# A change to a kernel

A Trainium2 kernel in raw Bass. Each change is traced through the code before it is run; then its result is given, and at the end why.

## The inputs

From the reference program:

~~~python
D_MODEL = 1024
BATCH = 1
SEQ = 256
DEPTH = 1
N_MEM = 256
MIX_WIDTH = D_MODEL
ML_HEADS = 4
ML_WIDTH = MIX_WIDTH // 2
ML_HEAD_DIM = ML_WIDTH // ML_HEADS
ML_CHUNK = 64
ML_CONV = 4
SWA_HEAD_DIM = 64
SWA_WIDTH = MIX_WIDTH - ML_WIDTH
SWA_HEADS = SWA_WIDTH // SWA_HEAD_DIM
SWA_KV_HEADS = SWA_HEADS // 4
SWA_GROUP = SWA_HEADS // SWA_KV_HEADS
SWA_KV_WIDTH = SWA_KV_HEADS * SWA_HEAD_DIM
WINDOW = 128
BLOCK = 128
REL_BUCKETS = 32
REL_MAX_DIST = 128
XA_HEADS = 4
XA_HEAD_DIM = D_MODEL // XA_HEADS
D_FF = 256 * ((8 * D_MODEL // 3 + 255) // 256)
FFN_CONV = 3
ALPHA = (2.0 * DEPTH) ** 0.25
BETA = (8.0 * DEPTH) ** -0.25
EPS = 1e-5
IN_SPLITS = (2 * ML_WIDTH, 3 * ML_WIDTH, 4 * ML_WIDTH, 4 * ML_WIDTH + ML_HEADS, 4 * ML_WIDTH + 2 * ML_HEADS, 4 * ML_WIDTH + 2 * ML_HEADS + SWA_WIDTH, 4 * ML_WIDTH + 2 * ML_HEADS + SWA_WIDTH + SWA_KV_WIDTH)
N_IN = IN_SPLITS[-1] + SWA_KV_WIDTH
f32 = jnp.float32
SC_WIDTH = D_MODEL // 4
SC_GROUPS = 4
SC_KERNEL = 3
def setup_inputs(seed=0):
    out = dict(first_inputs(seed))
    for name, value in second_inputs(seed + 1).items():
        if name != "x":
            out[name + "_2"] = value
    return out
def setup_inputs(seed=0):
    import zlib
    import numpy as np
    out = dict(_drawn_inputs(seed))
    spreads = {}
    factors = {'ml_conv_b': 8.0,
     'ml_i_bias': 42.468,
     'ml_norm_g': 4.99,
     'swa_sinks': 8.0,
     'ffn_conv_b': 5.156,
     'ssm_conv_b_2': 8.0,
     'ssm_d_2': 4.127,
     'ssm_norm_w_2': 5.217}
    for name, (base, spread) in spreads.items():
        noise = np.random.default_rng([zlib.crc32(name.encode()), seed]).standard_normal(out[name].shape)
        drawn = base * np.exp(spread * noise) if base else spread * noise
        out[name] = __import__('jax').numpy.asarray(drawn.astype(out[name].dtype))
    for name, factor in factors.items():
        out[name] = (out[name] * factor).astype(out[name].dtype)
    return out
~~~

## The kernel

This version passes the check below. Parts that the changes do not touch are left out, as marked.

~~~python
from contextlib import ExitStack
import numpy as np
import concourse.bass as bass
from concourse import mybir
F32 = mybir.dt.float32
F32R = mybir.dt.float32r
ALU = mybir.AluOpType
MUL, ADD, SUB, MAX, MIN = ALU.mult, ALU.add, ALU.subtract, ALU.max, ALU.min
ACT = mybir.ActivationFunctionType
AX = mybir.AxisListType.X
T = 256
ALPHA = 2.0 ** 0.25
LN_EPS = 1e-5
RMS_EPS = 1e-6
# ... lines 15 to 22 left out
    at = 0
# ... lines 24 to 33 left out
CON = {"ident": 0, "mneg": 128, "mstrict": 256, "tri": 384, "ones": 512, "o128": 640, "o256": 768,
# ... lines 35 to 37 left out
    def __init__(self, sem, step=1):
        self.sem, self.step, self.n, self.count, self.known = sem, step, 0, {}, False
    def up(self, *keys):
        self.n += self.step
        for key in keys:
            self.mark(key)
        return self.sem, self.step
# ... lines 45 to 48 left out
    def at(self, key):
        return self, self.count[key] if self.known else 0
# ... lines 51 to 55 left out
    def wait_ge(self, *ats):
        most = {}
        for signal, n in ats:
            most[signal] = max(n, most.get(signal, 0))
        for signal, n in most.items():
            if n > self.seen.get(signal, 0):
                self.seen[signal] = n
                self.e.wait_ge(signal.sem, n)
# ... lines 64 to 71 left out
    def get(self, name, bank, hold=False):
        while self.i % len(self.aps) in self.held:
            self.i += 1
        j = self.i % len(self.aps)
        self.i += 1
        before, self.user[j] = self.user[j], name
        bank[name] = self.aps[j]
        if hold:
            self.held.add(j)
        return self.aps[j], before
# ... lines 82 to 85 left out
        self.name, self.hi, self.lo = name, hi, lo
# ... lines 87 to 90 left out
def weight_plan(A):
# ... lines 92 to 101 left out
    def add(key, w, c0, kt, mod=0, spread=False):
        for k0 in range(0, kt, HALF):
            n = min(HALF, kt - k0)
            plan.append(((key, k0), plain(w, c0, k0, n), n, True))
            if spread and mod:
                add_mod(1)
                mod -= 1
        add_mod(mod)
    def add2(key, w, c0, key1, w1, c1, kt=8, mod=0):
        for k0 in range(0, kt, HALF):
# ... lines 112 to 114 left out
    def add_wide(key, w, c0, kt, mod=0):
        for k0 in range(0, kt, 2):
            part = (slice(0, 128), slice(0, 2), slice(0, 512),
                    w[k0 * 128:(k0 + 2) * 128, c0:c0 + 512].rearrange("(k p) c -> p k c", p=128))
            plan.append(((key, k0), [part], 2, "wide"))
        add_mod(mod)
# ... lines 121 to 127 left out
        for k0 in (0, 4):
# ... lines 129 to 133 left out
    for k0 in (0, 4):
# ... lines 135 to 163 left out
        add((n, 2), w2, P2[n], 8, mod=int(n[0] in "sz"))
# ... lines 165 to 169 left out
    for c in range(4):
        add(("yb", c), A["w_sb_out"], 256 * c, 2)
        if c < 2:
            add(("gl", 10 + c), w2, 2824 + 256 * (10 + c), 8)
    for c in range(4):
        add(("yc", c), A["w_ssm_out"], 256 * c, 4)
    add2(("wo", 0), A["w_o"], 0, ("wo", 1), A["w_o"], 256)
    for c in (2, 3):
        add(("wo", c), A["w_o"], 256 * c, 8)
    assert mods[0] >= 40, mods
    add2(("fi", 0), A["w_ffn_in"], 0, ("fi", 11), A["w_ffn_in"], 2816)
# ... lines 181 to 188 stand in the diff
        self.plan, self.slot, self.split = plan, slot, split
        self.next = self.used = 0
        self.open = [False] * NHL
# ... lines 192 to 217 left out
    def units_g(self, keys, kt, step=HALF):
        for k0 in range(0, kt, step):
# ... lines 220 to 224 left out
    def unit_g(self, key, kt, step=HALF):
        yield from self.units_g([key], kt, step)
    def units(self, keys, kt, step=HALF):
        run(self.units_g(keys, kt, step))
    def unit(self, key, kt, step=HALF):
        run(self.units_g([key], kt, step))
def run(g):
    for _ in g:
        pass
# ... lines 234 to 242 left out
def wide2(ap):
    return ap.rearrange("p (b t) -> p b t", t=T)
def over(ap, n):
    return ap.unsqueeze(1).to_broadcast([128, n, T])
UNITS = ((0, 1), (1, 1), (2, 2), (4, 2), (6, 2))
def build(nc, A, out):
    with ExitStack() as ctx:
# ... lines 250 to 253 left out
        def dma_in(name):
            return Signal(sem(name), 16)
# ... lines 256 to 260 left out
        X = sb("X", 2048)[:, :].rearrange("p (k t) -> p k t", t=T)
# ... lines 262 to 265 left out
        HIH = sb("HIH", 22 * TE, F32R)[:, :].rearrange("p (k t) -> p k t", t=TE)[:, :, 0:T]
        HIL = sb("HIL", 22 * TE, F32R)[:, :].rearrange("p (k t) -> p k t", t=TE)[:, :, 0:T]
        SQ = sb("SQ", 1024)[:, :].rearrange("p (a n) -> p a n", a=2)
        st = sb("st", 4 * T)[:, :].rearrange("p (a t) -> p a t", t=T)
        FA_N = 60 * 256
        FA = sb("FA", FA_N)
# ... lines 272 to 277 stand in the diff
        dve = Signal(sem("vector_done"))
        w_hi = Signal(sem("weight_high_half"))
        w_lo = Signal(sem("weight_low_half"))
        raw_in = [dma_in(f"raw{i}_loaded") for i in range(NRAW)]
        x_in = [dma_in(f"x{i}_loaded") for i in range(4)]
# ... lines 283 to 291 stand in the diff
        def fat(a, n):
            return fa(a, n).rearrange("p (k t) -> p k t", t=T)
        def fah(a):
            return fa(a, 3).rearrange("p (h n) -> p h n", h=2)
        def fam(a, n):
            return fa(a, n).rearrange("p (m c) -> p m c", m=2)
        def C(name, n=128, p=128):
            return con[0:p, CON[name]:CON[name] + n]
# ... lines 300 to 302 left out
        ones1, o1024 = con[:, CON["ones"]:CON["ones"] + 1], con[:, CON["o1024"]:CON["o1024"] + 1]
# ... lines 304 to 310 left out
        PT = [fa(a, 6).rearrange("p (x j q) -> p x j q", x=3, j=4) for a in (52, 22)]
        QC, OCF = fat(16, 8), fat(32, 8)
        PX = fa(24, 4).rearrange("p (s n m) -> p s n m", s=2, n=2)
        PY = fa(28, 4).rearrange("p (s m q) -> p s m q", s=2, m=2)
        GA, GB = [fat(16 + 2 * i, 2) for i in range(NG)], [fat(22 + 2 * i, 2) for i in range(NG)]
        A1, A2, QGA, QGT, HB, HF = fa(28, 1), fa(29, 1), fat(30, 2), fat(32, 2), fat(34, 8), fat(42, 4)
        Z, Q2, K2, V2, XS, BCT, XD = fat(0, 4), fat(4, 2), fat(6, 2), fam(8, 2), fat(10, 4), fat(14, 2), fam(16, 4)
        SCB, SCC, AR0, GLS = fat(20, 2), fat(22, 2), fah(20), fat(24, 16)
        ZT, LK, LM, GLC, CBS = fah(40), fah(43), fah(46), fat(49, 8), fa(57, 2)[:, 0:384]
# ... lines 320 to 325 stand in the diff
        SX = SMALL[:, 40:168]
        DC = [SMALL[:, 128 + 4 * i:132 + 4 * i] for i in range(2)]
        VR = [SMALL[:, 136 + 4 * i:140 + 4 * i] for i in range(2)]
        EC = SMALL[:, 152:160].rearrange("p (h m) -> p h m", m=2)
        MOD = SMALL[:, 168:424]
        GM = MOD[:, 72:104]
        FR = SMALL[:, 328:424]
        GG, BG, G2, GBN, CST = FR[:, 0:8], FR[:, 8:16], FR[:, 16:24], FR[:, 24:32], FR[:, 32:35]
        MV = FR[:, 36:42].rearrange("p (k j) -> p k j", j=3)
# ... lines 335 to 340 stand in the diff
        ac8, nac8, dt8 = ROWS[4][0:8, :], ROWS[5][0:8, :], ROWS[0][0:8, :]
        y3 = CH[:, 0:10].rearrange("p (m j) -> p m j", j=5)
        r3, r3b, s3 = CH[:, 12:14], CH[:, 14:16], CH[:, 16:18]
        ym = CH[:, 0:6].rearrange("p (j m) -> p j m", m=2)
        sm0, rm, rm2, pm = (CH[:, 8 + 2 * i:10 + 2 * i] for i in range(4))
        MNEG2 = C("mneg").unsqueeze(1).to_broadcast([128, 2, 128])
        MS2 = C("mstrict").unsqueeze(1).to_broadcast([128, 2, 128])
        xin, x1, x2, h2, mg, oc = (Inp(n, INH, INL) for n in ("xin", "x1", "x2", "h2", "mg", "oc"))
        xg = Inp("xg", INHX, INLX)
        mem, hid, hd = (Inp(n, HIH, HIL) for n in ("mem", "hid", "hd"))
        mix, h1 = (Inp(n, HIH[:, 8:16, :], HIL[:, 8:16, :]) for n in ("mix", "h1"))
# ... lines 352 to 355 left out
        chunk = {p[0]: i for i, p in enumerate(plan)}
# ... lines 357 to 365 left out
        def weight(i):
            key, _, n, kind = plan[i]
# ... lines 368 to 373 left out
        for (key, k0), _, n, kind in plan:
# ... lines 375 to 387 left out
        def part(i, k):
            return i if i else (0, k // 2)
        bank = {}
        def copied(name):
            if name is None:
                return act, 0
            return act.at(("out", name)) if ("out", name) in act.count else dve.at(("out", name))
        def tensor(e):
            w = Engine(e)
            lin, att = Banks(ps[0:3]), Banks(ps[3:8])
            def mul(o, l, r, start=True, stop=True):
                return e.matmul(o, l, r, start=start, stop=stop, skip_group_check=True)
            def three(o, lh, ll, rh, rl, first, last, low=(), weight_low=()):
                mul(o, lh, rh, start=first, stop=False)
                w.wait_ge(*weight_low)
                mul(o, ll, rh, start=False, stop=False)
                w.wait_ge(*low)
                return mul(o, lh, rl, start=False, stop=last)
            def columns(p):
                return [(p[:, 0:256], None, slice(0, 128)), (p[:, 256:512], None, slice(128, 256))]
            def halves(x, k):
                if x is mem:
                    i = chunk[("mem", 0), k // HALF * HALF]
                    return w_hi.at(i), w_lo.at(i)
                return act.at((x.name, "hi", k)), dve.at((x.name, "lo", k))
            def units_g(keys, kt, x, outs=columns):
                bs = [lin.get(("unit", key), bank) for key in keys]
                oo = [outs(b) for b, _ in bs]
                for _, before in bs:
                    w.wait_ge(copied(before))
                for k0 in range(0, kt, HALF):
                    n = min(HALF, kt - k0)
                    for k in range(n):
                        kk = k0 + k
                        for key, parts in zip(keys, oo):
                            i = chunk[key, k0]
                            hi, lo = weight(i)
                            hx, lx = halves(x, kk)
                            w.wait_ge(w_hi.at(part(i, k)), hx)
                            if parts[0][1] is not None:
                                w.wait_ge(w_lo.at(i), lx)
                            for j, (o, m, cs) in enumerate(parts):
                                first, last = kk == 0 and j == 0, kk == kt - 1
                                if m is None:
                                    t = three(o, hi[:, k, cs], lo[:, k, cs], x.hi[:, kk, :], x.lo[:, kk, :], first, last, [lx],
                                              [w_lo.at(part(i, k))])
                                else:
                                    tk = slice(m * 128, m * 128 + 128)
                                    t = three(o, x.hi[:, kk, tk], x.lo[:, kk, tk], hi[:, k, cs], lo[:, k, cs], first, last)
                            if kk == kt - 1:
                                t.then_inc(*mm.up(("unit", key)))
                            elif k == n - 1:
                                t.then_inc(*mm.up(("read", i)))
                    if k0 + HALF < kt:
# ... lines 442 to 467 stand in the diff
                for kk in range(8):
                    k0 = kk // HALF * HALF
                    for key, pair in zip(keys, bs):
                        i = chunk[key, k0]
                        hi, lo = weight(i)
                        w.wait_ge(w_hi.at(i), w_lo.at(i), act.at((x.name, "hi", kk)))
                        for j, (b, before) in enumerate(pair):
                            if kk == 0:
                                w.wait_ge(copied(before))
                            cs = slice(128 * j, 128 * j + 128)
# ... lines 478 to 481 left out
                            elif j == 1 and kk == k0 + HALF - 1:
                                t.then_inc(*mm.up(("read", i)))
# ... lines 484 to 488 left out
            def spread(o, v, key):
                w.wait_ge(con_in.at(0))
# ... lines 491 to 493 left out
            def column(o, v, m, ones, first=False, last=False):
                return mul(o, v[:, m * 128:(m + 1) * 128], ones, start=first, stop=last)
# ... lines 496 to 499 left out
            for c in range(4):
                unit(("qk", c), 8, xin)
                if c == 1:
                    b, before = att.get("bias", bank)
                    w.wait_ge(buckets_in.at(0), vec_in.at(0), copied(before))
# ... lines 505 to 547 left out
            def mlstm(hp):
# ... lines 549 to 575 left out
                for h in range(2):
                    cs = slice((h0 + h) * 128, (h0 + h + 1) * 128)
# ... lines 578 to 591 left out
                t.then_inc(*mm.up(("var", hp)))
                yield from across(("rv", hp), DN)
                yield 1
            def swa(g):
                P = slice(64 * g, 64 * g + 64)
                b, before = att.get(("l0", g), bank)
                w.wait_ge(copied(before), dve.at("sq"), dve.at("skv"))
# ... lines 599 to 601 left out
                for jj in range(2):
                    b, before = att.get(("l1", g, jj), bank)
                    w.wait_ge(copied(before))
# ... lines 605 to 611 left out
                for x in range(3):
                    b, before = att.get(("pt", g, x), bank)
                    w.wait_ge(copied(before), dve.at(("probs", g)))
# ... lines 615 to 618 left out
                w.wait_ge(act.at(("out", ("pt", g, 2))), *[copied(before) for _, before in bo])
# ... lines 620 to 624 left out
            mm.mark("before windows")
            bo = [att.get(("ao", n), bank, hold=True) for n in range(2)]
            rotate([swa(0), swa(1)], fill)
# ... lines 628 to 646 stand in the diff
                        t = column(b[:, 2 + m:3 + m], SQ[:, 1, i * T:(i + 1) * T], m, o1024, last=i == 1)
                t.then_inc(*mm.up((name, "sums")))
            def spread_bank(name, v):
                b, before = att.get(name, bank)
# ... lines 651 to 657 stand in the diff
                unit(("wout", c), 8, mix)
            mm.mark("x1 free")
            layer_norm("n1")
            mm.mark("before cross attention")
            run(units_g([("xq", 0), ("xq", 1)], 8, x1))
            unit(("xq", 2), 8, x1)
            unit(("xq", 3), 8, x1)
            mm.mark("oc free")
            for i in range(6):
                if i < 4:
                    b, before = att.get(("lx", i), bank)
                    w.wait_ge(copied(before), dve.at(("QC", i)), act.at("KV"))
# ... lines 670 to 673 left out
                    t.then_inc(*mm.up(("lx", i)))
                if 1 <= i < 5:
                    h = i - 1
                    b, before = att.get(("px", h), bank)
                    w.wait_ge(copied(before), dve.at(("PX", h)))
# ... lines 679 to 683 left out
                if i >= 2:
                    h = i - 2
                    b, before = att.get(("ox", h), bank)
                    w.wait_ge(copied(before), act.at(("out", ("px", h))))
# ... lines 688 to 785 left out
            def sbreak():
                for hp in range(2):
# ... lines 788 to 807 left out
                    for h in range(2):
                        P = slice(64 * h, 64 * h + 64)
                        cs = slice(hp * 128 + 64 * h, hp * 128 + 64 * h + 64)
# ... lines 811 to 828 left out
            def ssm_pair(g, hp, AR, n):
# ... lines 830 to 838 left out
                for h in range(2):
                    P = slice(64 * h, 64 * h + 64)
                    cs = slice((h0 + h) * 64, (h0 + h) * 64 + 64)
# ... lines 842 to 874 left out
            w.wait_ge(copied(beforeq), copied(befores), con_in.at(0), dve.at("mix q 2"), dve.at("mix d"))
# ... lines 876 to 889 left out
            for m in range(2):
                for i in range(2):
                    column(Ys[:, 1, m:m + 1], EB[:, i, :], m, o1024, last=i == 1)
            w.wait_ge(act.at("mix f 3"))
            for m in range(2):
                for i in range(2):
                    t = column(Ys[:, 2, m:m + 1], FB[:, i, :], m, o1024, last=i == 1)
            t.then_inc(*mm.up("mix y"))
            spread_bank("mix r", rm)
            spread_bank("mix r2", rm2)
            mm.mark("hd free")
# ... lines 901 to 911 stand in the diff
                key, _, n, kind = plan[i]
                if kind is None:
                    return
                src, hi = weight_raw(i)[:, 0:n, :], weight(i)[0]
                w.wait_ge(raw_in[i % NRAW].at(i), slot_read(i) if kind else (mm, 0))
                if i == 0:
                    for j in range(2):
                        e.activation(hi[:, 2 * j:2 * j + 2, :], src[:, 2 * j:2 * j + 2, :], ACT.Copy).then_inc(*w_hi.up((0, j), 0))
                    return
                if kind == "pairs":
                    for j in range(2):
                        sv = src.rearrange("p k (g j d) -> p k g j d", g=2, j=2)[:, :, :, j, :]
                        hv = hi[:, :, 128 * j:128 * j + 128].rearrange("p k (g d) -> p k g d", g=2)
                        e.activation(hv, sv, ACT.Copy).then_inc(*w_hi.up((i, j), i))
                else:
                    e.activation(hi, src, ACT.Copy).then_inc(*w_hi.up(i))
            ahead = Ahead(plan, slot, split)
            def put(x, k, n, src):
                e.activation(x.hi[:, k:k + n, :], src, ACT.Copy).then_inc(*act.up(*x.his(k, n)))
# ... lines 931 to 934 left out
            def preload(fn):
                w.wait_ge(con_in.at(0))
                e.activation(SN[0:1, 11:12], con[0:1, CON["ones"]:CON["ones"] + 1], fn).then_inc(*act.up())
            xT = A["xT"].rearrange("(k p) t -> p k t", p=128)
            for i in range(4):
                e.dma_start(X[:, 2 * i:2 * i + 2, :], xT[:, 2 * i:2 * i + 2, :]).then_inc(*x_in[i].up(0))
# ... lines 941 to 1053 left out
            def square(name, c, src, at, free):
                w.wait_ge(at, free)
                e.activation(wide2(SQ[:, int(c > 0), :]), src, ACT.Square).then_inc(*act.up((name, "sq", c)))
# ... lines 1057 to 1136 left out
            for c in range(4):
                ahead.unit(("down", c), 22)
                xc = X[:, 2 * c:2 * c + 2, :]
# ... lines 1140 to 1304 left out
            for c in range(4):
                if c > 1:
                    ahead.unit(("wo", c), 8)
                b, m2 = bank["unit", ("wo", c)], MO[:, 2 * c:2 * c + 2, :]
                w.wait_ge(mm.at(("unit", ("wo", c))), dve.at(("mix q", c - 1)) if c in (2, 3) else mm.at("n3 sums"))
                e.activation(wide2(SQ[:, int(c > 0), :]), wide2(b), ACT.Square).then_inc(*act.up(("mix q", c), *(["mix q 3"] if c == 3 else [])))
                for i in range(2):
                    k = 2 * c + i
                    w.wait_ge(mm.at(("unit", ("wo", c))), dve.at("mod 2"), *before)
                    e.activation(MO[:, k, :], b[:, i * T:(i + 1) * T], ACT.Copy, scale=GM[:, 16 + k:17 + k]).then_inc(
                        *act.up(*([("out", ("unit", ("wo", c)))] if i else [])))
                w.wait_ge(act.last(), *([dve.at(("mix f", c - 1))] if c > 1 else []), *before)
                e.activation(FB if c else FS, m2, ACT.Square).then_inc(*act.up(("mix f", c), *(["mix f 3"] if c == 3 else [])))
# ... lines 1318 to 1320 left out
            e.activation(sm0, sm0, ACT.Sqrt).then_inc(*act.up("mix deviation"))
            w.wait_ge(dve.at("mix square mean"))
            e.activation(pm, pm, ACT.Sqrt).then_inc(*act.up("mix root"))
            def scaled(k, n):
                for i in range(k, k + n):
                    w.wait_ge(dve.at(("h2 scaled", k)), dve.at("mod 2"))
# ... lines 1327 to 1337 left out
            def hd_put(c):
                w.wait_ge(dve.at(("GT", c)), mm.at("hd free"))
                put(hd, 2 * c, 2, GT[c % NG])
            ahead.units([("fi", 0), ("fi", 11)], 8)
            for c in range(11):
                if c:
                    ahead.unit(("fi", c), 8)
                w.wait_ge(mm.at(("unit", ("fi", c))), *([dve.at(("hd", "lo", 2 * (c - NG)))] if c >= NG else
                                                        [dve.at("before second ffn"), act.at("before second ffn")]))
                e.activation(GT[c % NG], wide2(bank["unit", ("fi", c)]), ACT.Silu).then_inc(*act.up(("out", ("unit", ("fi", c)))))
# ... lines 1348 to 1369 stand in the diff
                return e.tensor_tensor(o, a, b, op)
            def stt(o, a, s, b, op0, op1):
                return e.scalar_tensor_tensor(out=o, in0=a, scalar=s, in1=b, op0=op0, op1=op1)
            def ts(o, a, s1, s2, op0, op1=None):
                return e.tensor_scalar(o, a, s1, s2, op0, op1) if op1 else e.tensor_scalar(o, a, s1, None, op0)
            def then(*keys):
                w.wait_ge(dve.last())
            def split(i):
                key, _, n, kind = plan[i]
                if kind is None:
                    v = raw[:, i % NRAW * 1024:(i % NRAW + 1) * 1024]
                    w.wait_ge(raw_in[i % NRAW].at(i), act.at("silu c"))
                    e.scalar_tensor_tensor(out=v, in0=v, scalar=1.0, in1=CB[:, :], op0=MUL, op1=MUL,
                                           accum_out=MOD[:, key[1]:key[1] + 1]).then_inc(*dve.up(key))
                    return
                src, (hi, lo) = weight_raw(i)[:, 0:n, :], weight(i)
                w.wait_ge(raw_in[i % NRAW].at(i), slot_read(i) if kind else (mm, 0))
                if kind == "pairs":
                    for j in range(2):
                        sv = src.rearrange("p k (g j d) -> p k g j d", g=2, j=2)[:, :, :, j, :]
                        hv, lv = (v[:, :, 128 * j:128 * j + 128].rearrange("p k (g d) -> p k g d", g=2) for v in (hi, lo))
                        w.wait_ge(w_hi.at((i, j)))
                        tt(lv, sv, hv.bitcast(F32), SUB).then_inc(*w_lo.up(*([i] if j else [])))
                else:
                    for j in range(0 if i else 2):
                        w.wait_ge(w_hi.at((0, j)))
                        k = slice(2 * j, 2 * j + 2)
                        tt(lo[:, k, :], src[:, k, :], hi[:, k, :].bitcast(F32), SUB).then_inc(*w_lo.up((0, j), 0))
                    if i == 0:
                        return
                    w.wait_ge(w_hi.at(i))
                    tt(lo, src, hi.bitcast(F32), SUB).then_inc(*w_lo.up(i))
            ahead = Ahead(plan, slot, split)
            def put(x, k, n, src):
                w.wait_ge(act.at((x.name, "hi", k + n - 1)))
                tt(x.lo[:, k:k + n, :], src, x.hi[:, k:k + n, :].bitcast(F32), SUB).then_inc(*dve.up(*x.los(k, n)))
# ... lines 1406 to 1451 left out
                e.tensor_copy(VM[:, m, :], bank["unit", ("v", 0), m]).then_inc(*dve.up(("out", ("unit", ("v", 0), m)), "VM"))
# ... lines 1453 to 1457 left out
                e.tensor_copy(SKV.rearrange("p a t -> p (a t)"), bank["unit", ("skv", 0)]).then_inc(
                    *dve.up("skv", ("out", ("unit", ("skv", 0)))))
# ... lines 1460 to 1463 left out
                    e.tensor_copy(SQT[:, 2 * c:2 * c + 2, :], wide2(bank["unit", ("sq", c)])).then_inc(
                        *dve.up("sq", ("out", ("unit", ("sq", c)))))
# ... lines 1466 to 1523 left out
            def swa(g):
# ... lines 1525 to 1552 left out
                e.reciprocal(rs, rs).then_inc(*dve.up())
                then("rs")
                for n in range(2):
                    for j in range(4):
                        v = L[:, j, 0:128] if n == 0 else L[:, j, 128:384]
                        ts(v, v, rs[:, n, j:j + 1], None, MUL).then_inc(*dve.up(("probs", g)))
# ... lines 1559 to 1570 left out
            def resid(name, key, c):
                xc = X[:, 2 * c:2 * c + 2, :]
                w.wait_ge(mm.at(("unit", (key, c))), x_in[3].at(0))
                stt(xc, xc, ALPHA, wide2(bank["unit", (key, c)]), MUL, ADD).then_inc(*dve.up((name, "x", c), ("out", ("unit", (key, c)))))
            def squares(name, c, sq):
                w.wait_ge(act.at(sq))
                if c == 2:
                    w.wait_ge(dve.at((name, "q", 1)))
                tt(SQ[:, 0, :], SQ[:, 0, :], SQ[:, 1, :], ADD).then_inc(*dve.up((name, "q", c)))
            def values(name, c, free):
                w.wait_ge(dve.at((name, "x", c)), mm.at(free) if free else (mm, 0))
                if c == 2:
                    w.wait_ge(dve.at((name, "m", 1)))
                tt(XS_SUM, X[:, 0:2, :] if c == 1 else XS_SUM, X[:, 2 * c:2 * c + 2, :], ADD).then_inc(*dve.up((name, "m", c)))
            def fold(v, at, *keys):
# ... lines 1586 to 1600 stand in the diff
                    low = ahead.enter()
                w.wait_ge(mm.at((name, "sums")))
                e.tensor_copy(SN[:, 0:4], bank[name, "sums"][:, 0:4]).then_inc(*dve.up(("out", (name, "sums")), ((name, "mu"), "factor")))
                then("mean")
                tt(SN[:, 8:10], SN[:, 0:2], SN[:, 0:2], MUL).then_inc(*dve.up())
                then("mean squared")
                stt(SN[:, 2:4], SN[:, 2:4], LN_EPS, SN[:, 8:10], ADD, SUB).then_inc(*dve.up())
                then("variance")
                ts(SN[:, 2:4], SN[:, 2:4], LN_EPS, None, MAX).then_inc(*dve.up((name, "var")))
                w.wait_ge(act.at((name, "deviation")))
                e.reciprocal(SN[:, 6:8], SN[:, 4:6]).then_inc(*dve.up(((name, "r"), "factor")))
                bm, br = bank[name, "mu"], bank[name, "r"]
                def tail(k, n):
                    d = X[:, k:k + n, :]
                    w.wait_ge(act.at((inp.name, "hi of", k)))
                    if n == 1:
                        w.wait_ge(dve.at((name, "normed", k)), vec_in.at(0))
                        ts(d[:, 0, :], d[:, 0, :], V(gn, k), V(bn, k), MUL, ADD).then_inc(*dve.up())
# ... lines 1619 to 1621 left out
                    w.wait_ge(mm.at(free))
                    tt(inp.lo[:, k:k + n, :], d, inp.hi[:, k:k + n, :].bitcast(F32), SUB).then_inc(*dve.up(*inp.los(k, n)))
                pend = None
                for k, n in UNITS:
                    d = X[:, k:k + n, :]
                    w.wait_ge(mm.at((name, "mu")))
                    tt(d, d, over(bm[:, 0:T], n), SUB).then_inc(*dve.up(("out", (name, "mu"))))
                    w.wait_ge(mm.at((name, "r")), dve.last())
                    tt(d, d, over(br[:, 0:T], n), MUL).then_inc(*dve.up((name, "normed", k), ("out", (name, "r"))))
# ... lines 1631 to 1645 left out
                e.tensor_copy(QC[:, 2 * c:2 * c + 2, :], wide2(bank["unit", ("xq", c)])).then_inc(
                    *dve.up(("QC", c), ("out", ("unit", ("xq", c)))))
# ... lines 1648 to 1657 left out
                    e.tensor_reduce(mxx, wide2(bank["lx", i]), AX, MAX).then_inc(*dve.up())
# ... lines 1659 to 1731 left out
            for c in range(4):
                ahead.unit(("down", c), 22)
                xc = X[:, 2 * c:2 * c + 2, :]
# ... lines 1735 to 1833 left out
            e.tensor_copy(V2, wide2(bank["unit", ("v", 2)])).then_inc(*dve.up("V2", ("out", ("unit", ("v", 2)))))
# ... lines 1835 to 1870 left out
            e.tensor_copy(SCC, wide2(bank["unit", ("scc", 2)])).then_inc(*dve.up(("out", ("unit", ("scc", 2)))))
# ... lines 1872 to 2050 left out
            def branch(k, n):
                d, xc = MO[:, k:k + n, :], X[:, k:k + n, :]
# ... lines 2053 to 2056 left out
            def scaled(k, n):
                w.wait_ge(mm.at("mix r2"), dve.at(("mixed", k)))
                tt(MO[:, k:k + n, :], X[:, k:k + n, :], over(br2[:, 0:T], n), MUL).then_inc(*dve.up(("h2 scaled", k), ("out", "mix r2")))
            def low(k, n):
                w.wait_ge(act.at(("h2", "hi of", k)))
                if n == 1:
                    w.wait_ge(dve.at(("h2 scaled", k)))
                    ts(MO[:, k, :], MO[:, k, :], GM[:, 8 + k:9 + k], MOD[:, 24 + k:25 + k], MUL, ADD).then_inc(*dve.up())
# ... lines 2065 to 2070 left out
            e.reciprocal(rm2, pm).then_inc(*dve.up(("mix r2", "factor")))
# ... lines 2072 to 2088 left out
            def hd_put(c):
                w.wait_ge(dve.at(("GT", c)), mm.at("hd free"))
                put(hd, 2 * c, 2, GT[c % NG])
            ahead.units([("fi", 0), ("fi", 11)], 8)
            for c in range(11):
# ... lines 2094 to 2098 left out
                w.wait_ge(mm.at(("unit", ("fi", 11 + c))), act.at(("out", ("unit", ("fi", c)))))
                tt(v, v, wide2(bank["unit", ("fi", 11 + c)]), MUL).then_inc(*dve.up(("GT", c), ("out", ("unit", ("fi", 11 + c)))))
            hd_put(10)
# ... lines 2102 to 2120 stand in the diff
                if i == 2:
                    e.dma_start(vec[:, :], A["vecs"]).then_inc(*vec_in.up(0))
                if i == 4:
                    e.dma_start(CB[:, :], bass.AP(tensor=A["c"].tensor, offset=0, ap=[[0, 128], [1, 1024]])).then_inc(*c_in.up(0))
                    e.dma_start(con[:, :], A["consts"]).then_inc(*con_in.up(0))
                if i >= NRAW:
# ... lines 2127 to 2129 left out
                    else:
                        w.wait_ge(w_hi.at(i - NRAW), w_lo.at(i - NRAW))
                landed = raw_in[i % NRAW]
                if kind is None:
                    e.dma_start(raw[:, i % NRAW * 1024:(i % NRAW + 1) * 1024], src).then_inc(*landed.up(i))
# ... lines 2135 to 2144 stand in the diff
            w.wait_ge(raw_in[1].at(1))
            e.dma_start(BOH[0:32, :], A["buckets"][0:32, :]).then_inc(*buckets_in.up(0))
            e.dma_start(BNEG, bass.AP(tensor=A["buckets"].tensor, offset=32 * 384, ap=[[0, 128], [1, 384]])).then_inc(*masked_in.up(0))
            w.wait_ge(dve.at(("out", "bias")))
            e.dma_start(sv.rearrange("r h n -> (r h) n"), BGV).then_inc(*table_out.up(0))
            w.wait_ge(table_out.at(0))
# ... lines 2151 to 2156 stand in the diff
            signal.total, signal.n, signal.known = signal.n, 0, True
        block = ctx.enter_context(nc.Block())
        @block.sync
# ... lines 2160 to 2221 left out
def kernel(**inputs):
# ... lines 2223 to 2225 left out
    a = {k: np.asarray(v) for k, v in inputs.items()}
    arrays = {"consts": _consts(), "buckets": _buckets(), "vecs": _vecs(a),
              "xT": np.ascontiguousarray(a["x"][0].T), "memT": np.ascontiguousarray(a["mem"][0].T),
              "w_in": a["w_in"][0], "w_out": a["w_out"][0], "xa_wq": a["xa_wq"][0], "xa_wkv": a["xa_wkv"][0],
              "xa_wo": a["xa_wo"][0], "ffn_w_up": a["ffn_w_up"][0], "ffn_w_down": a["ffn_w_down"][0],
              "mod_wT": a["mod_w_2"][0].T, "c": a["c_2"], "w_in_2": a["w_in_2"][0], "w_sc_out": a["w_sc_out_2"][0],
              "w_sb_out": a["w_sb_out_2"][0], "w_ssm_out": a["w_ssm_out_2"][0], "w_o": a["w_o_2"][0],
              "w_ffn_in": a["w_ffn_in_2"][0], "w_ffn_out": a["w_ffn_out_2"][0]}
# ... lines 2234 to 2240 stand in the diff
~~~

## The check

Each version is built for the chip and then run in the instruction-level simulator with its race detector on. The run must end, and the outputs must be finite and agree with the reference within bounds. A version can fail by a data race, a semaphore race, a deadlock, NaN or inf, wrong values, a read of memory that it has not written, or a refusal by the build. The simulator fills memory that was never written with NaN and refuses most reads of bytes that still belong to an earlier tile. The race detector takes semaphore waits and drains, with what follows from them, as order. Queue order serves between TensorE's matmuls and transposes, except in the row-tile case below; on another engine it does not order a compute instruction's write after an earlier compute instruction's read, whatever the distance. It also counts as data races, when nothing orders them, two engines on one PSUM bank and 32-partition quadrant, reads included; two matmuls from different row tiles of one tiling mode into one bank and quadrant; and two Pool instructions in which different Q7 cores both read or both write the same 16 partitions, the cores being counted from each operand's start partition. A wait on an engine's compute instruction covers its earlier compute instructions. Most reads of SBUF or PSUM bytes last written under another tensor's name are refused, padding included.

## Change 1, to the kernel above

~~~diff
--- before.py
+++ after.py
@@ -181,8 +181,8 @@
     for c in range(1, 11):
         add(("fi", c), A["w_ffn_in"], 256 * c, 8, mod=1)
         add(("fi", 11 + c), A["w_ffn_in"], 2816 + 256 * c, 8)
-    for c in range(4):
-        add(("fo", c), A["w_ffn_out"], 256 * c, 22)
+    for c in range(2):
+        add_wide(("fo", c), A["w_ffn_out"], 512 * c, 22)
     return plan
 class Ahead:
     def __init__(self, plan, slot, split):
@@ -272,6 +272,7 @@
         SMALL = sb("small", 448)
         CB = sb("cb", 1024)
         ps = [ctx.enter_context(nc.psum_tensor(f"ps{i}", [128, 512], F32))[:, :] for i in range(8)]
+        gain = nc.dram_tensor("gain", [1024], F32).ap()
         sv = nc.dram_tensor("toeplitz", [16, 8, 384], F32).ap()
         mm = Signal(sem("matmuls_done"))
         act = Signal(sem("scalar_done"))
@@ -283,9 +284,10 @@
         vec_in, con_in, c_in = dma_in("vectors_loaded"), dma_in("constants_loaded"), dma_in("c_loaded")
         buckets_in, masked_in = dma_in("buckets_loaded"), dma_in("masks_loaded")
         table_out, bias_in = dma_in("bias_table_stored"), dma_in("bias_rows_loaded")
+        gain_out, gain_in = dma_in("gain_stored"), dma_in("gain_rows_loaded")
         out_done = dma_in("output_stored")
         signals = [mm, act, dve, w_hi, w_lo, *raw_in, *x_in, vec_in, con_in, c_in, buckets_in, masked_in,
-                   table_out, bias_in, out_done]
+                   table_out, bias_in, gain_out, gain_in, out_done]
         def fa(a, n):
             assert (a + n) * 256 <= FA_N
             return FA[:, a * 256:(a + n) * 256]
@@ -320,6 +322,8 @@
         MO = fat(0, 8)
         DA, DB, EA, EB, FS, FB = (fat(8 + 2 * i, 2) for i in range(6))
         GT = [fat(8 + 2 * i, 2) for i in range(NG)]
+        XR, OR = fam(16, 8), fam(24, 8)
+        GROW = fa(32, 4)
         UC = SMALL[:, 0:8].rearrange("p (m h) -> p m h", m=2)
         SM = [[SMALL[:, 8 + 80 * g + 8 * i:16 + 80 * g + 8 * i].rearrange("p (n j) -> p n j", n=2) for i in range(4)]
               for g in range(2)]
@@ -335,6 +339,7 @@
         CH = FR[:, 42:66]
         CV = [[FR[:, 66 + 6 * i + 3 * j:69 + 6 * i + 3 * j] for j in range(2)] for i in range(2)]
         SN = SMALL[:, 424:436]
+        SS, VP, VR4, SD4, RR = (CH[:, a:a + n] for a, n in ((0, 4), (4, 2), (6, 2), (8, 2), (10, 2)))
         XS_SUM = st[:, 0:2, :]
         MB, RB = st[:, 0, :], st[:, 1, :]
         Mx, FM, U = ROWS[2][0:4, :], ROWS[1][0:4, :], ROWS[6][0:4, :]
@@ -442,26 +447,31 @@
                         yield
             def unit(key, kt, x, outs=columns):
                 run(units_g([key], kt, x, outs))
-            def wide_g(key, kt, x):
-                bs = [lin.get(("unit", key, m), bank) for m in range(2)]
-                for k0 in range(0, kt, 2):
-                    i = chunk[key, k0]
+            def wide_g(key, kt, x, pool=lin, apart=0):
+                bs = [pool.get(("unit", key, m), bank) for m in range(2)]
+                def step(kk, m):
+                    i, k = chunk[key, kk // 2 * 2], kk % 2
                     hi, lo = weight(i)
-                    for k in range(2):
-                        kk = k0 + k
-                        hx, lx = halves(x, kk)
-                        w.wait_ge(w_hi.at(i), w_lo.at(i), hx, lx)
-                        for m, (b, before) in enumerate(bs):
-                            if kk == 0:
-                                w.wait_ge(copied(before))
-                            tk = slice(m * 128, m * 128 + 128)
-                            t = three(b, x.hi[:, kk, tk], x.lo[:, kk, tk], hi[:, k, :], lo[:, k, :], kk == 0, kk == kt - 1)
-                            if kk == kt - 1:
-                                t.then_inc(*mm.up(("unit", key, m)))
-                            elif m == 1 and k == 1:
-                                t.then_inc(*mm.up(("read", i)))
-                    if k0 + 2 < kt:
+                    hx, lx = halves(x, kk)
+                    w.wait_ge(w_hi.at(i), w_lo.at(i), hx, lx)
+                    b, before = bs[m]
+                    if kk == 0:
+                        w.wait_ge(copied(before))
+                    tk = slice(m * 128, m * 128 + 128)
+                    t = three(b, x.hi[:, kk, tk], x.lo[:, kk, tk], hi[:, k, :], lo[:, k, :], kk == 0, kk == kt - 1)
+                    if kk == kt - 1:
+                        t.then_inc(*mm.up(("unit", key, m)))
+                    elif m == 1 and k == 1:
+                        t.then_inc(*mm.up(("read", i)))
+                both = kt - 2 * apart
+                for kk in range(both):
+                    for m in range(2):
+                        step(kk, m)
+                    if kk % 2 and kk + 1 < kt:
                         yield
+                for m in range(2 if apart else 0):
+                    for kk in range(both, kt):
+                        step(kk, m)
             def late_g(keys, x, n):
                 bs = [[p.get(("unit", key, j), bank, hold=True) for j, p in enumerate((lin, att))] for key in keys]
                 w.wait_ge(act.at(("xg", "hi ext")), dve.at(("xg", "lo ext")))
@@ -628,19 +638,17 @@
             att.release(("ao", 0))
             att.release(("ao", 1))
             run(fill)
-            def row_sums(name, c, src, mean):
+            def row_sums(name, c, src):
                 b, before = att.get((name, "sums"), bank)
-                w.wait_ge(con_in.at(0), copied(before), *([dve.at((name, "sum"))] if mean else []), dve.at((name, "square")))
+                w.wait_ge(con_in.at(0), copied(before), dve.at((name, "sum")), dve.at((name, "square")))
                 for m in range(2):
-                    if mean:
-                        column(b[:, m:m + 1], st[:, 0, :], m, o1024, m == 0)
-                    t = column(b[:, 2 + m:3 + m], SQ[:, 0, 0:T], m, o1024, m == 0 and not mean)
+                    column(b[:, m:m + 1], st[:, 0, :], m, o1024, m == 0)
+                    t = column(b[:, 2 + m:3 + m], SQ[:, 0, 0:T], m, o1024)
                 t.then_inc(*mm.up((name, "early")))
-                if mean:
-                    w.wait_ge(dve.at((name, "x", 3)))
-                    for m in range(2):
-                        for i in range(2):
-                            t = column(b[:, m:m + 1], src[:, i, :], m, o1024, last=i == 1)
+                w.wait_ge(dve.at((name, "x", 3)))
+                for m in range(2):
+                    for i in range(2):
+                        column(b[:, m:m + 1], src[:, i, :], m, o1024, last=i == 1)
                 w.wait_ge(act.at((name, "sq", 3)))
                 for m in range(2):
                     for i in range(2):
@@ -651,7 +659,7 @@
                 w.wait_ge(con_in.at(0), dve.at((name, "factor")), copied(before))
                 spread(b, v, name)
             def layer_norm(name):
-                row_sums(name, 3, X[:, 6:8, :], True)
+                row_sums(name, 3, X[:, 6:8, :])
                 spread_bank((name, "mu"), SN[:, 0:2])
                 spread_bank((name, "r"), SN[:, 6:8])
             for c in range(4):
@@ -901,11 +909,16 @@
             run(units_g([("fi", 0), ("fi", 11)], 8, h2))
             for c in range(1, 11):
                 unit(("fi", c), 8, h2)
+                if c < 3:
+                    for half in range(2):
+                        b, before = att.get(("xr", c - 1, half), bank)
+                        w.wait_ge(copied(before), dve.at(("mixed", 6)))
+                        for k in range(4):
+                            t = e.transpose(b[:, k * 128:(k + 1) * 128], X[:, 4 * half + k, (c - 1) * 128:c * 128], C("ident"))
+                        t.then_inc(*mm.up(("xr", c - 1, half)))
                 unit(("fi", 11 + c), 8, h2)
-            for c in range(4):
-                unit(("fo", c), 22, hd)
-            row_sums("fo", 3, None, False)
-            spread_bank(("fo", "r"), SN[:, 6:8])
+            run(wide_g(("fo", 0), 22, hd))
+            run(wide_g(("fo", 1), 22, hd, att, 2))
         def scalar(e):
             w = Engine(e)
             def split(i):
@@ -1348,22 +1361,24 @@
                 if c:
                     hd_put(c - 1)
                     ahead.unit(("fi", 11 + c), 8)
+                if c in (1, 2):
+                    for half in range(2):
+                        w.wait_ge(mm.at(("xr", c - 1, half)), dve.at("before second ffn"), act.at("before second ffn"))
+                        e.activation(XR[:, c - 1, half * 512:half * 512 + 512], bank["xr", c - 1, half], ACT.Copy).then_inc(
+                            *act.up(("out", ("xr", c - 1, half))))
             hd_put(10)
             act.mark("before last norm")
-            for c in range(4):
-                ahead.unit(("fo", c), 22)
-                b = bank["unit", ("fo", c)]
-                square("fo", c, wide2(b), mm.at(("unit", ("fo", c))),
-                       dve.at(("fo", "q", c - 1)) if c in (2, 3) else mm.at("mix q"))
-                if c == 2:
+            for c in range(2):
+                ahead.unit(("fo", c), 22, 2)
+                for m in range(2):
+                    w.wait_ge(mm.at(("unit", ("fo", c), m)), mm.at("mix q"), dve.at("before last norm"), act.at("before last norm"))
+                    e.activation(SQ[:, m, :], bank["unit", ("fo", c), m], ACT.Square, accum_out=SS[:, 2 * c + m:2 * c + m + 1]).then_inc(
+                        *act.up(("fo sq", c, m)))
+                    if c:
+                        w.wait_ge(dve.at(("fo var", m)))
+                        e.activation(SD4[:, m:m + 1], VR4[:, m:m + 1], ACT.Sqrt).then_inc(*act.up(("fo deviation", m)))
+                if c == 0:
                     preload(ACT.Sqrt)
-                for i in range(2):
-                    k = 2 * c + i
-                    w.wait_ge(mm.at(("unit", ("fo", c))), dve.at("mod 3"), dve.at("before last norm"), act.at("before last norm"))
-                    e.activation(MO[:, k, :], b[:, i * T:(i + 1) * T], ACT.Copy, scale=GM[:, 24 + k:25 + k]).then_inc(
-                        *act.up(*([("out", ("unit", ("fo", c)))] if i else [])))
-            w.wait_ge(dve.at(("out", ("fo", "sums"))))
-            e.activation(SN[:, 4:6], SN[:, 2:4], ACT.Sqrt).then_inc(*act.up("fo deviation"))
         def vector(e):
             w = Engine(e)
             def tt(o, a, b, op):
@@ -1586,15 +1601,13 @@
                 w.wait_ge(dve.at(at))
                 tt(v[:, 0, :], v[:, 0, :], v[:, 1, :], ADD).then_inc(*dve.up(*keys))
             SQ0 = wide2(SQ[:, 0, :])
-            def stats(name, c, free, mean=True):
+            def stats(name, c, free):
                 if c in (1, 2):
                     squares(name, c, (name, "sq", c))
-                    if mean:
-                        values(name, c, free)
+                    values(name, c, free)
                 if c == 2:
                     fold(SQ0, (name, "q", 2), (name, "square"))
-                    if mean:
-                        fold(st, (name, "m", 2), (name, "sum"))
+                    fold(st, (name, "m", 2), (name, "sum"))
             def layer_norm(name, gn, bn, inp, free):
                 low = None
                 if ahead.next < len(plan) and plan[ahead.next][3] is True and ahead.room():
@@ -2102,19 +2115,24 @@
             dve.mark("before last norm")
             mod_bias(40, 48)
             tt(GM[:, 24:32], MOD[:, 40:48], V("g_post_ffn", n=8), MUL).then_inc(*dve.up("mod 3"))
-            for c in range(4):
-                ahead.unit(("fo", c), 22)
-                stats("fo", c, None, False)
-            w.wait_ge(mm.at(("fo", "sums")))
-            ts(SN[:, 2:4], bank["fo", "sums"][:, 2:4], RMS_EPS, None, ADD).then_inc(*dve.up(("out", ("fo", "sums"))))
-            w.wait_ge(act.at("fo deviation"))
-            e.reciprocal(SN[:, 6:8], SN[:, 4:6]).then_inc(*dve.up((("fo", "r"), "factor")))
-            for c in range(4):
-                m2, xc = MO[:, 2 * c:2 * c + 2, :], X[:, 2 * c:2 * c + 2, :]
-                w.wait_ge(mm.at(("fo", "r")), act.at(("out", ("unit", ("fo", 3)))))
-                tt(m2, m2, over(bank["fo", "r"][:, 0:T], 2), MUL).then_inc(*dve.up())
-                then("m2")
-                tt(xc, m2, xc, ADD).then_inc(*dve.up(("final", c)))
+            for c in range(2):
+                ahead.unit(("fo", c), 22, 2)
+                for m in range(2):
+                    cs = slice(512 * c, 512 * c + 512)
+                    w.wait_ge(mm.at(("unit", ("fo", c), m)), gain_in.at(0), dve.at("before last norm"), act.at("before last norm"))
+                    tt(OR[:, m, cs], bank["unit", ("fo", c), m], GROW[:, cs], MUL).then_inc(*dve.up(("scaled rows", c, m)))
+                    w.wait_ge(act.at(("fo sq", c, m)))
+                    if c == 0:
+                        ts(VP[:, m:m + 1], SS[:, m:m + 1], 1.0 / 1024, RMS_EPS, MUL, ADD).then_inc(*dve.up(("fo part", m)))
+                        continue
+                    w.wait_ge(dve.at(("fo part", m)))
+                    stt(VR4[:, m:m + 1], SS[:, 2 + m:3 + m], 1.0 / 1024, VP[:, m:m + 1], MUL, ADD).then_inc(*dve.up(("fo var", m)))
+                    w.wait_ge(act.at(("fo deviation", m)))
+                    e.reciprocal(RR[:, m:m + 1], SD4[:, m:m + 1]).then_inc(*dve.up(("fo factor", m)))
+                    w.wait_ge(dve.at(("fo factor", m)), dve.at(("scaled rows", c, m)), act.at(("out", ("xr", m, 1))))
+                    for h in range(2):
+                        v = OR[:, m, 512 * h:512 * h + 512]
+                        stt(v, v, RR[:, m:m + 1], XR[:, m, 512 * h:512 * h + 512], MUL, ADD).then_inc(*dve.up(("final", m, h)))
         def sync(e):
             w = Engine(e)
             for i, (key, src, n, kind) in enumerate(plan):
@@ -2135,10 +2153,11 @@
                 else:
                     for ps_, ks, cs, part in src:
                         e.dma_start(weight_raw(i)[ps_, ks, cs], part).then_inc(*landed.up(i))
-            o = out.rearrange("(k p) t -> p k t", p=128)
-            for c in range(4):
-                w.wait_ge(dve.at(("final", c)))
-                e.dma_start(o[:, 2 * c:2 * c + 2, :], X[:, 2 * c:2 * c + 2, :]).then_inc(*out_done.up("all"))
+            for m in range(2):
+                for h in range(2):
+                    w.wait_ge(dve.at(("final", m, h)))
+                    e.dma_start(out[128 * m:128 * m + 128, 512 * h:512 * h + 512], OR[:, m, 512 * h:512 * h + 512]).then_inc(
+                        *out_done.up("all"))
             w.wait_ge(out_done.at("all"))
         def gpsimd(e):
             w = Engine(e)
@@ -2151,6 +2170,10 @@
             for i in range(8):
                 skewed = bass.AP(tensor=sv.tensor, offset=127 - 16 * i, ap=[[8 * 384 - 1, 16], [384, 8], [1, 256]])
                 e.dma_start(BI[16 * i:16 * i + 16, :, :], skewed).then_inc(*bias_in.up(0))
+            w.wait_ge(dve.at("mod 3"))
+            e.dma_start(gain.rearrange("(k p) -> p k", p=128), GM[:, 24:32], allow_slow_non_contiguous=True).then_inc(*gain_out.up(0))
+            w.wait_ge(gain_out.at(0), dve.at("before last norm"), act.at("before last norm"))
+            e.dma_start(GROW, bass.AP(tensor=gain.tensor, offset=0, ap=[[0, 128], [1, 1024]])).then_inc(*gain_in.up(0))
         for program in (tensor, scalar, vector, sync, gpsimd):
             program(Blank())
         for signal in signals:
@@ -2234,7 +2257,7 @@
     arrays = {k: np.ascontiguousarray(v) for k, v in arrays.items()}
     aps = {k: nc.dram_tensor(f"in_{k}", v.shape, mybir.dt.from_np(v.dtype), kind="ExternalInput").ap()
            for k, v in arrays.items()}
-    out = nc.dram_tensor("out_T", (1024, 256), F32, kind="ExternalOutput").ap()
+    out = nc.dram_tensor("out_rows", (256, 1024), F32, kind="ExternalOutput").ap()
     build(nc, aps, out)
     r = _run(nc, [{f"in_{k}": v for k, v in arrays.items()}], core_ids=[0])
-    return np.ascontiguousarray(r.results[0]["out_T"].T).reshape(1, 256, 1024)
+    return r.results[0]["out_rows"].reshape(1, 256, 1024)
~~~

### Trace

1. The hunks, in order.
- Plan: four `add(("fo", c), ...)` become two `add_wide(("fo", c), ..., 512 * c, 22)`, 11 chunks each.
- New DRAM tensor `gain` [1024]; DMA signals `gain_out`, `gain_in`, both added to `signals`.
- `XR, OR = fam(16, 8), fam(24, 8)`, `GROW = fa(32, 4)` in FA; `SS, VP, VR4, SD4, RR` in `CH[:, 0:12]`.
- `wide_g` gains `pool` and `apart`; banks `("unit", key, m)`.
- `row_sums` and `stats` lose `mean`.
- Tensor: transposes of X into `att` banks `("xr", c - 1, half)`; `fo` runs through `wide_g`, first on `lin`, then on `att` with `apart` 2.
- Scalar: copies into XR; Square from the `fo` banks with `accum_out=SS`; Sqrt into SD4.
- Vector: `tt` from the `fo` banks into OR; VP, VR4, RR; final `stt`.
- Sync: four stores from OR. Gpsimd: GM to `gain`, `gain` to GROW. Output becomes (256, 1024).

2. Shapes and ranges. XR covers FA blocks 16 to 23, OR 24 to 31, GROW 32 to 35, all below 60. `fam(16, 8)` is 2048 columns with m=2, so each row block has 1024 columns. GROW has 1024. GT starts at block 8 and spans 2·NG blocks; the value of NG is left out. The weight columns are 0:512 and 512:1024, and k0 runs 0 to 20, rows up to 22·128 = 2816. Each matmul output is one [128, 512] fp32 bank, which fits.

3. `wide_g` with `apart=0`: both = 22, kk runs 0 to 21, m inside; the yield comes at odd kk below 21, as the old `k0 + 2 < kt` did. `("read", i)` is marked at m 1, k 1 except at kk 21, as before. With `apart=2`: both = 18, then m 0 runs kk 18 to 21, then m 1 does. The m 0 tail needs chunks k0=18 and k0=20 split together. Does that deadlock? Only if chunk 20's slot waits on `("read", i)` of chunk 18, which needs a ring of one slot. NHL and `slot_read` are left out; `units_g` with two keys already consumes chunks in alternation. The read mark of chunk 18 comes at m 1, kk 19, after both m 0 reads in TensorE order, so it covers them.

4. The `mean` removal. Every remaining caller passed `True` or the default. One `t =` is dropped in the middle loop; the next `then_inc` uses the `t` of the last loop, unchanged.

5. The transposes. They wait `dve.at(("mixed", 6))` and `copied(before)`. UNITS ends at k=6, and a wait on an instruction covers the engine's earlier ones; the body of `branch` that writes X is left out. c=1 gives tokens 0:128, c=2 tokens 128:256; column `half*512 + k*128 + p` is feature `(4*half + k)*128 + p`, which matches the row layout. Four fp32 transposes into one bank accumulate nothing. The Scalar copy waits `mm.at(("xr", ...))` and marks `("out", ("xr", ...))`; it is the only reader of those banks. Cycle test: copy `("xr", 0, *)` is issued at the end of Scalar's c=1, and its own wait on `mm` needs only TensorE work before `("fi", 12)`. `att` has five banks and four are taken, so no xr bank waits on another xr copy unless banks are held.

6. Bank reuse for `fo`. `("fo", 0)` takes two `lin` banks whose earlier users are `fi` units with `out` marks. `("fo", 1)` takes the fifth `att` bank and then the bank of `("xr", 0, 0)`, whose `out` is marked on `act`. The new code never marks `("out", ("unit", ("fo", c), m))`, and no later `get` takes those four banks, so `copied` is never asked for them.

7. The readers of `bank["unit", ("fo", c), m]`. Scalar, c=0, m=0:
`w.wait_ge(mm.at(("unit", ("fo", c), m)), mm.at("mix q"), dve.at("before last norm"), act.at("before last norm"))`, then `e.activation(SQ[:, m, :], bank[...], ACT.Square, accum_out=...)`.
Vector, c=0, m=0:
`w.wait_ge(mm.at(("unit", ("fo", c), m)), gain_in.at(0), dve.at("before last norm"), act.at("before last norm"))`, then `tt(OR[:, m, cs], bank[...], GROW[:, cs], MUL)`.
Both read all 512 columns on all 128 partitions of one bank. Does any wait order them?
- Vector's `w.wait_ge(act.at(("fo sq", c, m)))` stands after the `tt`, so it orders only the SS read.
- `act.at("before last norm")` is marked before the `fo` loop, so before the Square.
- `gain_in` follows from `mod 3` and the two `before last norm` marks, none of them after the Square.
- Scalar never waits on `("scaled rows", c, m)`; `dve.at("before last norm")` precedes the `tt`.
- `ahead.unit(("fo", 0), 22, 2)` issues splits before both reads on each engine. The splits for chunks of `("fo", 1)`, with VectorE's `w_hi` waits, are issued after m 0 and m 1 of c=0 on both engines, or before both reads; neither places one read before the other.

Both engines are released by the same `mm` count. The Trainium skill, PSUM — Partial Sum Buffer, states that a ScalarE read and a VectorE read of one bank and quadrant at once raise the collision error, and the check counts this as a data race. The removed code had both readers of the `fo` bank, Square and Copy, on ScalarE; the change moves the second to VectorE without a wait.

8. The other trips. c=0, m=1: Vector has waited only for `("fo sq", 0, 0)`, and Scalar has no new wait on `dve`; unordered again. c=1, m=0: the same. c=1, m=1: Scalar has waited `("fo var", 0)`, which precedes Vector's `tt` for m 1, and Vector has waited `("fo deviation", 0)`, which precedes the Square for m 1. All four banks are exposed.

9. Remaining places. `SQ[:, m, :]` is written at c=0 and c=1 on ScalarE and nobody reads it. SS columns are 0, 1, 2, 3; VP reads 0 and 1, VR4 reads 2 and 3, each after `fo sq`. The sum is (S0 + S1)/1024 + RMS_EPS, then Sqrt and reciprocal, each behind a wait. The final `stt` waits `("scaled rows", 1, m)`, covering c=0, and `("out", ("xr", m, 1))`, covering half 0. The `gain` store puts `GM[p, 24 + k]` at `k*128 + p`, the feature index; the reload waits `gain_out.at(0)`. The store has 1024 single-element runs and passes `allow_slow_non_contiguous=True`. Each output store waits its own `("final", m, h)`.

10. Weighing. No printed line forces a refusal by the build or a deadlock, and the arithmetic matches the old normalisation. The ordering gap of step 7 is in the wait graph on every schedule and is first met at `("fo", 0)`, m 0, before any output is stored. The run is expected to be stopped by the race detector for ScalarE and VectorE reading one PSUM bank without order.

Verdict before the run: it fails with a data race (chance of passing: 4 in 100).

### Result

The version failed with a data race.

~~~text
PsumBankConflict: PSUM bank conflict (core 0): DVE READ(ps2) and the earlier Activation READ(ps2) both use PSUM bank 2, partitions 0-31, and nothing orders them: the earlier instruction is Activation instruction #642 and engine DVE is only synchronized with Activation instructions through #641.
Prior Instruction I-9249 : ACT Activation wait:S[scalar_done]>=376 out=[dt.float32@SQ_set:[[1024, 128], [1, 512]], dt.float32@small_set+370:[[448, 128], [1, 1]]] in=[dt.float32@ps2_set:[[512, 128], [1, 512]], 0, 1, 0] func=ActivationFunctionType.Square  update:S[scalar_done]++1
Current Instruction I-11545 : DVE TensorTensor wait:S[gain_rows_loaded]>=16 out=[dt.float32@FA_set+6144:[[15360, 128], [1, 512]]] in=[dt.float32@ps2_set:[[512, 128], [1, 512]], dt.float32@FA_set+8192:[[15360, 128], [1, 512]]] op=AluOpType.mult  update:S[vector_done]++1
~~~

## Trying a fix

Step 7 found this fault. Activation instruction #642 is the Square of `("fo", 0)`, m 0, on ps2; the DVE TensorTensor is the multiply by `GROW`, and DVE is synchronized only through #641. The multiply must wait for `("fo sq", c, m)`, which cures step 8's three banks too.

~~~diff
--- before.py
+++ after.py
@@ -2120,7 +2120,6 @@
                 for m in range(2):
                     cs = slice(512 * c, 512 * c + 512)
-                    w.wait_ge(mm.at(("unit", ("fo", c), m)), gain_in.at(0), dve.at("before last norm"), act.at("before last norm"))
+                    w.wait_ge(mm.at(("unit", ("fo", c), m)), gain_in.at(0), dve.at("before last norm"), act.at(("fo sq", c, m)))
                     tt(OR[:, m, cs], bank["unit", ("fo", c), m], GROW[:, cs], MUL).then_inc(*dve.up(("scaled rows", c, m)))
-                    w.wait_ge(act.at(("fo sq", c, m)))
                     if c == 0:
                         ts(VP[:, m:m + 1], SS[:, m:m + 1], 1.0 / 1024, RMS_EPS, MUL, ADD).then_inc(*dve.up(("fo part", m)))
~~~

Each multiply now starts after the Square of its own bank. That Square follows `act.mark("before last norm")`, so the replaced wait stays covered, as do the reads of `SS`. No circle arises: the Square waits for no multiply of its own bank, and Sqrt waits only for `("fo var", m)`, after that Square. No count or space changes. What remains is a fault in the later stores or normalisation, or in left-out lines, which the first stop could have hidden. Chance of passing: 86 in 100.

The patched version passed the check.

The run confirms the patch, though it was not run on a chip. It cures the fault: on all four `fo` banks the VectorE multiply now follows the ScalarE Square. It gives up only the overlap of those two reads of one bank; a multiply may still run beside the Square of the other bank. Every part of the change is kept, and the printed code shows no other place to mend. The multiply need not be the one that waits: a Square that waits for the multiply of its bank, with VectorE's `fo sq` wait left after the multiply, would order the two reads as well (not run).

## Why change 1 failed

The Trainium skill, PSUM — Partial Sum Buffer, gives the rule: two engines may not access one bank and quadrant at once, reads included. Before the change both readers of a `fo` bank, Square and Copy, ran on ScalarE, so no such pair existed.

On a chip (not run), overlapping reads raise the collision error with status 1004 and mostly return wrong data, by the same page.

The trace in hindsight. Step 7 decided it: it set the Square and the `tt` side by side and showed that the `fo sq` wait comes after the `tt`. Step 10 placed the first conflict at `("fo", 0)`, m 0, which the output address FA_set+6144 = 24·256, the start of OR, confirms. Step 2 rested on the unprinted NG, step 3 on `slot_read` and NHL, step 5 on the body of `branch` and on no `att` bank being held. The patched version leaves those lines unchanged and passes, so in the simulator the `apart` tail does not deadlock, XR does not clash with GT, and the `gain` store builds. The trace named no second fault, and the run showed none.

To carry over. When a change puts two accesses to one PSUM bank and 32-partition quadrant on different engines, check that the waits order them, in either direction, reads included. A wait that stands after an engine's own access does not hold that access back, and a shared wait on the matmul does not order two readers.
